# A change to a kernel

A Trainium2 kernel in Tile for eight cores. Each change is traced through the code before it is run; then its result is given, and at the end why.

## The inputs

From the reference program:

~~~python
D_MODEL = 2048
BATCH = 1
SEQ = 256
DEPTH = 1
EPS = 1e-6
N_BRANCH = 3
BRANCH_WIDTH = D_MODEL // 4
SGU_GROUPS = 8
SGU_GROUP_DIM = BRANCH_WIDTH // SGU_GROUPS
SGU_CHUNK = 128
MOBA_HEADS = 8
MOBA_HEAD_DIM = BRANCH_WIDTH // MOBA_HEADS
MOBA_BLOCK = 256
MOBA_TOPK = 3
MOBA_QBLOCK = 64
POOL_WINDOWS = (2, 4, 8, 16)
POOL_GROUPS = 4
POOL_GROUP_DIM = BRANCH_WIDTH // POOL_GROUPS
IN_SPLIT_POINTS = tuple(BRANCH_WIDTH * i for i in range(1, 7))
IN_WIDTH = 6 * BRANCH_WIDTH + N_BRANCH * D_MODEL
D_FF = 11 * D_MODEL // 4
CONV_WIDTH = 3
N_MOD = 6
kernel_name = "hybrid_sgu_moba_pool_block"
_first_inputs = setup_float32
_narrow_inputs = setup_float32
~~~

The reference program's inputs, by name, type and shape, before any split over the cores:

~~~text
x: bfloat16 [1, 256, 2048]
c: bfloat16 [1, 2048]
g_pre_mix: bfloat16 [1, 2048]
g_post_mix: bfloat16 [1, 2048]
g_pre_ffn: bfloat16 [1, 2048]
g_post_ffn: bfloat16 [1, 2048]
w_ada: bfloat16 [1, 2048, 12288]
b_ada: bfloat16 [1, 12288]
w_in: bfloat16 [1, 2048, 9216]
b_in: bfloat16 [1, 9216]
sgu_norm_g: bfloat16 [1, 512]
sgu_w: bfloat16 [1, 8, 128, 128]
sgu_b: bfloat16 [1, 8, 128]
pool_w: bfloat16 [1, 4, 128, 128]
pool_scale: bfloat16 [1, 512]
w_sgu_out: bfloat16 [1, 512, 2048]
w_moba_out: bfloat16 [1, 512, 2048]
w_pool_out: bfloat16 [1, 512, 2048]
w_out: bfloat16 [1, 2048, 2048]
w_up: bfloat16 [1, 2048, 11264]
w_conv: bfloat16 [1, 3, 11264]
b_conv: bfloat16 [1, 11264]
w_down: bfloat16 [1, 5632, 2048]
~~~

## The kernel

This version passes the check below.

~~~python
import ml_dtypes
import numpy as np
import concourse.bass as bass
from concourse import mybir
F32 = mybir.dt.float32
BF = mybir.dt.bfloat16
ACT = mybir.ActivationFunctionType
ALU = mybir.AluOpType
AX = mybir.AxisListType
EPS = 1e-6
ALL = ("core_a", "core_b", "hbm")
GROUPS = [list(range(8))]
def input_shard_spec():
    return {
        "w_sgu_out": (None, None, ALL),
        "w_moba_out": (None, None, ALL),
        "w_pool_out": (None, None, ALL),
        "w_out": (None, ALL, None),
        "w_down": (None, ALL, None),
        "sgu_w": (None, ALL, None, None),
        "sgu_b": (None, ALL, None),
        "sgu_norm_g": (None, ALL),
    }
def _const_tables():
    i = np.arange(128)
    ident = np.eye(128, dtype=np.float32)
    keep = (i[:, None] <= i[None, :]).astype(np.float32)
    k = np.arange(256)
    rel = k[None, :] - (128 + i[:, None])
    dist = np.where(rel <= 0, rel, -1e30).astype(np.float32)
    core = np.zeros((8, 128, 385), np.float32)
    for c in range(8):
        w = (2, 4, 8, 16)[c // 2]
        a = np.zeros((256, 256), np.float32)
        for tt in range(256):
            lo = max(tt + 1 - w, 0)
            a[lo : tt + 1, tt] = 1.0 / min(tt + 1, w)
        a -= np.eye(256, dtype=np.float32)
        core[c, :, 0:128] = a[0:128, 0:128]
        core[c, :, 128:256] = a[0:128, 128:256]
        core[c, :, 256:384] = a[128:256, 128:256]
        core[c, :, 384] = 2.0 ** -(c + 1)
    bf = ml_dtypes.bfloat16
    return ident.astype(bf), np.concatenate([keep, dist], axis=1).astype(bf), core.reshape(1024, 385).astype(bf)
def kernel(tc, ins, outs):
    nc = tc.nc
    V, S, G, T = nc.vector, nc.scalar, nc.gpsimd, nc.tensor
    ident_np, mask_np, core_np = _const_tables()
    ident_t = nc.inline_tensor(ident_np, name="own_ident_tbl")
    mask_t = nc.inline_tensor(mask_np, name="own_mask_tbl")
    core_t = nc.inline_tensor(core_np, name="own_core_tbl")
    x = ins["x"][0]
    w_ada, w_in, w_up, w_down = ins["w_ada"][0], ins["w_in"][0], ins["w_up"][0], ins["w_down"][0]
    b_in, b_ada = ins["b_in"][0], ins["b_ada"][0]
    with (
        tc.sbuf_pool(name="sb", bufs=1) as sb,
        tc.sbuf_pool(name="wk", bufs=2) as wk,
        tc.sbuf_pool(name="wr", bufs=6) as wr,
        tc.sbuf_pool(name="wf", bufs=6) as wf,
        tc.sbuf_pool(name="wc", bufs=6) as wc,
        tc.psum_pool(name="ps", bufs=8) as pp,
    ):
        def bank(shape, dt=F32, name="bank"):
            return pp.tile(shape, dt, name=name, tag="bank")
        chain, hold, win = [], [], [1150000]
        def load(out, in_, window=None):
            d = nc.sync.dma_start(out=out, in_=in_)
            size = 2 * int(np.prod(out.shape))
            window = window or win[0]
            i, total = len(chain), size
            while i and total + chain[i - 1][1] <= window:
                i -= 1
                total += chain[i][1]
            if i:
                tc.add_manual_dep(
                    d.ins, chain[i - 1][0].ins.name,
                    mybir.DependencyInfo(mybir.DependencyClass.Sync, mybir.DependencyReason.DATA),
                    reason="few loads in flight",
                )
            if hold:
                tc.add_manual_dep(
                    d.ins, hold.pop().ins.name,
                    mybir.DependencyInfo(mybir.DependencyClass.Sync, mybir.DependencyReason.DATA),
                    reason="exchange goes first",
                )
            chain.append((d, size))
            return d
        bigA = sb.tile([128, 4096], BF, name="bigA")
        bigB = sb.tile([128, 4096], BF, name="bigB")
        xg = bigA[:].rearrange("p (r f) -> p r f", r=8)
        rs = [bigA[:, 2048 * h : 2048 * h + 2048].rearrange("p (r f) -> p r f", r=8) for h in range(2)]
        y_r = [
            [bigB[:, 512 * (4 * h + b) : 512 * (4 * h + b) + 512].rearrange("p (i f) -> p i f", i=4) for b in range(3)]
            for h in range(2)
        ]
        h2g = [bigB[:, 2048 * h : 2048 * h + 2048].rearrange("p (r f) -> p r f", r=8) for h in range(2)]
        og = h2g
        modg1 = sb.tile([128, 8, 4], F32, name="modg1")
        modg2a = sb.tile([128, 8, 2], F32, name="modg2a")
        modg2b = sb.tile([128, 8, 4], F32, name="modg2b")
        modg3 = sb.tile([128, 8, 2], F32, name="modg3")
        st_r = [sb.tile([128, 8, 6], F32, name=f"st_r{h}") for h in range(2)]
        pr_r = [sb.tile([128, 8, 64], BF, name=f"pr_r{h}") for h in range(2)]
        outs_sh = [bigA, bigB, modg1, modg2a, modg2b, modg3, *st_r, *pr_r]
        wa1 = [wr.tile([128, 8, 256], BF, name=f"wa1_{i}", tag="ring") for i in range(4)]
        wb = [sb.tile([128, 8, 384], BF, name=f"wb{i}", tag=f"wb{i}") for i in range(2)]
        wgt = [[sb.tile([128, 8, 256], BF, name=f"wgt{b}{kk}", tag=f"big{2 * b + kk}") for kk in range(2)] for b in range(3)]
        wbr = [sb.tile([128, 4, 256], BF, name=f"wbr{b}") for b in range(2)]
        wpo = sb.tile([128, 4, 256], BF, name="wpo")
        wou = sb.tile([128, 2, 2048], BF, name="wou", tag="wou")
        hT = sb.tile([128, 16, 256], BF, name="hT", tag="hT")
        xo = sb.tile([128, 512], BF, name="xo")
        xres = [sb.tile([128, 256], BF, name=f"xres{h}") for h in range(2)]
        idt = sb.tile([128, 128], BF, name="idt")
        msk = sb.tile([128, 384], BF, name="msk")
        cort = sb.tile([128, 385], BF, name="cort")
        rows1 = sb.tile([128, 128], BF, name="rows1")
        rows2 = sb.tile([8, 704], BF, name="rows2")
        rows3 = sb.tile([9, 256], BF, name="rows3")
        sgw = sb.tile([128, 128], BF, name="sgw")
        plw = sb.tile([128, 4, 128], BF, name="plw")
        brow = sb.tile([1, 384], BF, name="brow")
        gbc = sb.tile([128, 64], BF, name="gbc")
        gp8 = sb.tile([8, 2, 256], BF, name="gp8")
        ident = idt[:]
        keep = msk[:, 0:128]
        dist = msk[:, 128:384]
        with tc.collective(replica_groups=GROUPS, shared_outs=[t[:] for t in outs_sh], sems=24) as cc, tc.manual_schedule():
            sem_i = [0]
            def send(pieces, dst, **pat):
                sem = cc.sems[sem_i[0]]
                sem_i[0] += 1
                total = 0
                for o, i in pieces:
                    total += cc.remote_dma_broadcast_einops(o, i, remote_sem=sem, **pat)
                cc.wait_inc(sem, total, acquire=[dst])
            def rows_of(ap):
                return ap.rearrange("(r p) -> r p", p=128)
            V.memset(rows1[:], 0.0)
            mhalf = sb.tile([128, 1], F32, name="mhalf")
            V.memset(mhalf[:], -0.5)
            ones = sb.tile([1, 128], BF, name="ones")
            V.memset(ones[:], 1.0)
            pid_sp = nc.sync.partition_id()
            first = sb.tile([1, 128], F32, name="first")
            S.activation(first[:], ones[:], ACT.Gelu_apprx_tanh)
            S.dma_start(out=idt[:], in_=ident_t[:, :])
            S.dma_start(out=rows1[0:16, :], in_=rows_of(ins["c"][0]))
            S.dma_start(out=wpo[:], in_=ins["w_pool_out"][0].rearrange("(g p) n -> p g n", p=128))
            S.dma_start(out=rows1[16:32, :], in_=rows_of(ins["g_pre_mix"][0]))
            S.dma_start(out=wbr[0][:], in_=ins["w_sgu_out"][0].rearrange("(p i) n -> p i n", i=4))
            G.dma_start(out=rows1[32:36, :], in_=rows_of(ins["pool_scale"][0]))
            G.dma_start(out=rows1[36:37, :], in_=ins["sgu_b"][0])
            nc.sync.dma_start(
                out=xo[:], in_=x[bass.ds(pid_sp * 32, 32), :].rearrange("t (q f) -> (t q) f", q=4)
            )
            def load_k(t, w, kk, col, n):
                for j in range(2):
                    r0 = 1024 * kk + 512 * j
                    load(
                        t[:, 4 * j : 4 * j + 4, :],
                        w[r0 : r0 + 512, bass.ds(pid_sp * n + col, n)].rearrange("(k p) n -> p k n", p=128),
                    )
            for kk in range(2):
                for m in range(2):
                    load_k(wa1[2 * kk + m], w_ada, kk, 2048 * m, 256)
            def load_up(i, js=(0, 1)):
                tags = {"A2": "wb0", "B2": "wb1", "A3": "hT", "B3": "wou"}
                for half, nm in ((0, "A"), (1, "B")):
                    key = f"{nm}{i}"
                    if key not in wu:
                        wu[key] = sb.tile([128, 4, 768 - 64 * half], BF, name="wu" + key, tag=tags.get(key, "wu" + key))
                for j in js:
                    for half, nm in ((0, "A"), (1, "B")):
                        r0 = 512 * i + 256 * j
                        load(
                            wu[f"{nm}{i}"][:, 2 * j : 2 * j + 2, 0:704],
                            w_up[r0 : r0 + 256, bass.ds(pid_sp * 704 + 5632 * half, 704)].rearrange(
                                "(k p) n -> p k n", p=128
                            ),
                        )
            def load_down():
                for i in range(6):
                    wd.append(sb.tile([128, 2048], BF, name=f"wd{i}", tag=f"big{i}"))
                load(wd[5][64:128, :], w_down[640:704, :])
                for i in range(5):
                    for n in range(2):
                        s = slice(1024 * n, 1024 * n + 1024)
                        load(wd[i][:, s], w_down[128 * i : 128 * i + 128, s])
                for kk in range(2):
                    t = wr.tile([128, 8, 256], BF, name=f"wa3_{kk}", tag="ring")
                    load_k(t, w_ada, kk, 2048 * 5, 256)
                    wa3.append(t)
            def load_mixer(after):
                hold.append(after)
                for kk in range(2):
                    load_k(wb[kk], w_in, kk, 0, 384)
                for b in range(3):
                    for kk in range(2):
                        load_k(wgt[b][kk], w_in, kk, 3072 + 2048 * b, 256)
                win[0] = 850000
                load(wbr[1][:], ins["w_moba_out"][0].rearrange("(p i) n -> p i n", i=4))
                for n in range(2):
                    for k in range(2):
                        load(
                            wou[:, k, 1024 * n : 1024 * n + 1024],
                            ins["w_out"][0, 128 * k : 128 * k + 128, 1024 * n : 1024 * n + 1024],
                        )
                for m in (2, 4, 3):
                    for kk in range(2):
                        t = wr.tile([128, 8, 256], BF, name=f"wa2_{m}{kk}", tag="ring")
                        load_k(t, w_ada, kk, 2048 * m, 256)
                        wa2.append(t)
            wu, wd, wa2, wa3 = {}, [], [], []
            pid_g = nc.gpsimd.partition_id()
            G.dma_start(out=rows3[0:6, :], in_=b_ada.rearrange("(m n) -> m n", m=6)[:, bass.ds(pid_g * 256, 256)])
            G.dma_start(
                out=rows3[6:9, :], in_=b_in[3072:9216].rearrange("(m n) -> m n", m=3)[:, bass.ds(pid_g * 256, 256)]
            )
            G.dma_start(out=rows1[40:56, :], in_=rows_of(ins["g_pre_ffn"][0]))
            pid_v = nc.vector.partition_id()
            grp = sb.tile([128, 48], F32, name="grp")
            V.tensor_reduce(grp[:, 0:16], ident.rearrange("p (t q) -> p t q", q=8), AX.X, ALU.add)
            V.tensor_reduce(grp[:, 16:48], ident.rearrange("p (t q) -> p t q", q=4), AX.X, ALU.add)
            blk = sb.tile([128, 16, 8], F32, name="blk")
            blk4 = sb.tile([128, 32, 4], F32, name="blk4")
            V.tensor_scalar(
                blk4[:], grp[:, 16:48].rearrange("p (t o) -> p t o", o=1).broadcast_to([128, 32, 4]), 1.0 / 2048.0, None, ALU.mult
            )
            V.tensor_scalar(
                blk[:], grp[:, 0:16].rearrange("p (t o) -> p t o", o=1).broadcast_to([128, 16, 8]), 1.0 / 2048.0, None, ALU.mult
            )
            perm = sb.tile([128, 128], BF, name="perm")
            V.tensor_copy(perm[:].rearrange("p (t q) -> p t q", q=8), ident.rearrange("p (q t) -> p t q", q=8))
            sel = sb.tile([8, 16, 8], BF, name="sel")
            V.tensor_copy(sel[:], idt[0:8, 0:8].rearrange("p (o q) -> p o q", o=1).broadcast_to([8, 16, 8]))
            def rstd_of(var_ap, name):
                ve = wk.tile([128, 1], F32, name="ve", tag="ve_" + name)
                V.tensor_scalar(ve[:], var_ap, EPS, None, ALU.add)
                r = wk.tile([128, 1], F32, name=name, tag=name)
                G.tensor_tensor(r[:], ve[:], mhalf[:], ALU.pow)
                return r
            def token_rstd(src, name, block, width):
                junk = wk.tile([128, width], BF, name="jk", tag="jk")
                s = wk.tile([128, 1], F32, name="s", tag="s_" + name)
                S.activation(junk[:], src, ACT.Square, accum_out=s[:])
                pm = bank([128, 1])
                T.matmul(pm[:], block, s[:], start=True, stop=True)
                return rstd_of(pm[:], name)
            r = token_rstd(xo[:], "rx", blk4[:].rearrange("p t q -> p (t q)"), 512)
            xn = sb.tile([128, 512], BF, name="xn")
            V.tensor_scalar(xn[:], xo[:], r[:, 0:1], None, ALU.mult)
            px = bank([128, 4, 128], BF)
            for i in range(4):
                T.transpose(px[:, i, :], xn[:, 128 * i : 128 * i + 128], ident)
            xs = sb.tile([128, 512], BF, name="xs")
            V.tensor_copy(
                xs[:].rearrange("p (q i t) -> p q i t", q=4, i=4), px[:].rearrange("p i (t q) -> p q i t", q=4)
            )
            behind = sb.tile([1, 1], BF, name="behind")
            G.tensor_copy(behind[:], wa1[2][0:1, 7, 0:1])
            send([(xg, xs[:])], xg, repeat="R p f -> S p R f")
            tp = bank([128, 128], BF)
            T.transpose(tp[:], rows1[:], ident)
            vec = sb.tile([128, 56], F32, name="vec")
            V.tensor_copy(vec[:], tp[:, 0:56])
            gpre, psc, sgb, gpre2 = vec[:, 16:32], vec[:, 32:36], vec[:, 36:37], vec[:, 40:56]
            th = sb.tile([128, 16], F32, name="th")
            S.activation(th[:], vec[:, 0:16], ACT.Tanh, scale=0.5)
            cnd = sb.tile([128, 16], F32, name="cnd")
            V.scalar_tensor_tensor(cnd[:], th[:], 1.0, vec[:, 0:16], ALU.add, ALU.mult)
            cond = sb.tile([128, 16], BF, name="cond")
            V.tensor_scalar(cond[:], cnd[:], 0.5, None, ALU.mult)
            t3 = bank([128, 2, 10], BF)
            for e in range(2):
                T.transpose(t3[:, e, 0:9], rows3[:, 128 * e : 128 * e + 128], idt[0:9, 0:9])
            vec3 = sb.tile([128, 9, 2], F32, name="vec3")
            V.tensor_copy(vec3[:].rearrange("p m e -> p e m"), t3[:, :, 0:9])
            bgh = sb.tile([128, 6], F32, name="bgh")
            V.tensor_scalar(bgh[:], vec3[:, 6:9, :].rearrange("p m e -> p (m e)"), 0.5, None, ALU.mult)
            for g in range(4):
                S.activation(wpo[:, g, :], wpo[:, g, :], ACT.Copy, scale=psc[:, g : g + 1])
            pb = [sb.tile([128, 22, 64], BF, name=f"pb{h}") for h in range(2)]
            G.dma_start(out=brow[:], in_=b_in[bass.ds(pid_g * 384, 384)].rearrange("(o n) -> o n", o=1))
            G.dma_start(out=cort[:], in_=core_t[bass.ds(pid_g * 128, 128), :])
            G.dma_start(out=gbc[:], in_=ins["sgu_norm_g"][0].rearrange("(o n) -> o n", o=1).broadcast_to([128, 64]))
            for h in range(2):
                G.memset(pb[h][:], 0.0)
            def warm_up(n):
                warm = bank([128, 256])
                for _ in range(n):
                    T.matmul(warm[:], ident, xs[:, 0:256], start=True, stop=True)
            def gemv(parts, dst, fill=()):
                pm = bank([128, 2 * len(parts)])
                last = (1, len(parts) - 1, 1, 7)
                for kk in range(2):
                    for i, (tiles, m) in enumerate(parts):
                        if fill:
                            warm_up(fill[2 * kk + i])
                        for e in range(2):
                            for k in range(8):
                                T.matmul(
                                    pm[:, 2 * i + e : 2 * i + e + 1],
                                    tiles[kk][:, k, 128 * e : 128 * e + 128],
                                    cond[:, 8 * kk + k : 8 * kk + k + 1],
                                    start=(kk, i, e, k) == (0, 0, 0, 0),
                                    stop=(kk, i, e, k) == last,
                                )
                for i, (tiles, m) in enumerate(parts):
                    d = V.tensor_tensor(dst[:, 2 * i : 2 * i + 2], pm[:, 2 * i : 2 * i + 2], vec3[:, m, :], ALU.add)
                return d
            ml1 = sb.tile([128, 4], F32, name="ml1")
            load_mixer(gemv([((wa1[0], wa1[2]), 0), ((wa1[1], wa1[3]), 1)], ml1, (0, 0, 5, 6)))
            send([(modg1[:], ml1[:])], modg1[:], repeat="R p f -> S p R f")
            for n in range(3):
                G.dma_start(
                    out=(msk, sgw, plw)[n][:],
                    in_=(mask_t[:, :], ins["sgu_w"][0, 0], ins["pool_w"][0].rearrange("g (p r) d -> (g p) r d", r=4))[n],
                )
            for n in range(2):
                G.dma_start(out=gp8[:, n, :], in_=ins[("g_post_mix", "g_post_ffn")[n]][0].rearrange("(q f) -> q f", q=8))
            for h in range(2):
                G.dma_start(
                    out=xres[h][:], in_=x[bass.ds(pid_g * 16 + 128 * h, 16), :].rearrange("t (q f) -> (t q) f", q=8)
                )
            G.dma_start(
                out=rows2[0:6, :],
                in_=ins["w_conv"][0].rearrange("v (a n) -> (v a) n", a=2)[:, bass.ds(pid_g * 704, 704)],
            )
            G.dma_start(
                out=rows2[6:8, :], in_=ins["b_conv"][0].rearrange("(a n) -> a n", a=2)[:, bass.ds(pid_g * 704, 704)]
            )
            warm_up(10)
            a1 = sb.tile([128, 8, 2], F32, name="a1")
            V.scalar_tensor_tensor(
                a1[:], modg1[:, :, 2:4], 1.0, gpre.rearrange("p (r e) -> p r e", e=2), ALU.add, ALU.mult
            )
            for j in range(16):
                o = hT[:, j, :].rearrange("p (r t) -> p r t", r=8)
                i = xg[:, :, 32 * j : 32 * j + 32]
                sc, sh = a1[:, j // 2, j % 2 : j % 2 + 1], modg1[:, j // 2, j % 2 : j % 2 + 1]
                if j % 3 == 1:
                    S.activation(o, i, ACT.Identity, bias=sh, scale=sc)
                else:
                    V.tensor_scalar(o, i, sc, sh, ALU.mult, ALU.add)
            sec = [sb.tile([128, 6, 64], BF, name=f"sec{h}") for h in range(2)]
            qT = sb.tile([64, 256], BF, name="qT")
            kT = sb.tile([64, 256], BF, name="kT")
            gu_g = [sb.tile([128, 64], F32, name=f"gug{h}") for h in range(2)]
            gu_b = [sb.tile([128, 64], F32, name=f"gub{h}") for h in range(2)]
            gvv = [sb.tile([128, 2, 64], F32, name=f"gvv{h}") for h in range(2)]
            rot = (pid_v * 6) % 8
            def project(h):
                tok = slice(128 * h, 128 * h + 128)
                pt = bank([128, 384])
                for k in range(16):
                    T.matmul(pt[:], hT[:, k, tok], wb[k // 8][:, k % 8, :], start=k == 0, stop=False)
                T.matmul(pt[:], ones[:], brow[:], start=False, stop=True)
                p6 = pt[:].rearrange("p (s n) -> p s n", n=64)
                V.tensor_copy(pb[h][:, bass.ds(rot + 8, 6), :], p6)
                V.tensor_copy(pb[h][:, bass.ds(rot, 6), :], p6)
                send(
                    [(pr_r[h][:], pb[h][:, 8:16, :].rearrange("p s f -> p (s f)"))], pr_r[h][:],
                    rearrange="R p (S f) -> S p R f",
                )
            def sections(h):
                for s in (1, 0, 2, 3, 5, 4):
                    V.tensor_copy(sec[h][:, s, :], pr_r[h][:, bass.ds((pid_v + 8 * s) // 6, 1), :].rearrange("p o f -> p (o f)"))
                    if s == 1:
                        S.activation(gvv[h][:, 1, :], sec[h][:, 1, :], ACT.Gelu_apprx_tanh)
                    if s == 0:
                        S.activation(gvv[h][:, 0, :], sec[h][:, 0, :], ACT.Gelu_apprx_tanh)
            def sgu_stats(h):
                st = sb.tile([128, 6], F32, name=f"st{h}")
                V.bn_stats(st[:], gvv[h][:, 1, :])
                send([(st_r[h][:], st[:])], st_r[h][:], repeat="R p f -> S p R f")
            def sgu_gates(h):
                V.tensor_tensor(gu_g[h][:], gvv[h][:, 0, :], gbc[:], ALU.mult)
                V.tensor_scalar(gu_b[h][:], gvv[h][:, 0, :], sgb, None, ALU.mult)
            def share_y(h, b, src):
                send([(y_r[h][b], src)], y_r[h][b], repeat="R (p i) f -> S (R p) i f", sizes={"i": 4, "p": 16})
            def qk(h):
                tok = slice(128 * h, 128 * h + 128)
                pq = bank([128, 128], BF)
                T.transpose(pq[:], sec[h][:, 2:4, :].rearrange("p s n -> p (s n)"), ident)
                V.tensor_scalar(qT[:, tok], pq[0:64, :], 0.125, None, ALU.mult)
                V.tensor_copy(kT[:, tok], pq[64:128, :])
            def pool_branch(h):
                po = bank([64, 128])
                if h == 0:
                    T.matmul(po[:], sec[0][:, 5, :], cort[:, 0:128], start=True, stop=True)
                else:
                    T.matmul(po[:], sec[0][:, 5, :], cort[:, 128:256], start=True, stop=False)
                    T.matmul(po[:], sec[1][:, 5, :], cort[:, 256:384], start=False, stop=True)
                yp = sb.tile([64, 128], BF, name=f"yp{h}")
                V.tensor_copy(yp[:], po[:])
                share_y(h, 2, yp[:])
            def moba_scores(h):
                n = 128 * (h + 1)
                sc = bank([128, 256])
                T.matmul(sc[:, 0:n], qT[:, 128 * h : 128 * h + 128], kT[:, 0:n], start=True, stop=True)
                lg = wf.tile([128, 256], F32, name="lg", tag="f1k")
                V.scalar_tensor_tensor(lg[:, 0:n], dist[:, 256 - n : 256], slope[:, 0:1], sc[:, 0:n], ALU.mult, ALU.add)
                mx = wk.tile([128, 1], F32, name="mx", tag="mx")
                V.tensor_reduce(mx[:], lg[:, 0:n], AX.X, ALU.max, negate=True)
                ex = wf.tile([128, 256], F32, name="ex", tag="f1k")
                sm = wk.tile([128, 1], F32, name="sm", tag="sm")
                S.activation(ex[:, 0:n], lg[:, 0:n], ACT.Exp, bias=mx[:, 0:1], accum_out=sm[:])
                return ex, sm
            def moba_probs(h, ex, sm):
                n = 128 * (h + 1)
                ri = wk.tile([128, 1], F32, name="ri", tag="ri")
                V.reciprocal(ri[:], sm[:])
                pr = wk.tile([128, 256], BF, name="pr", tag="pr")
                V.tensor_scalar(pr[:, 0:n], ex[:, 0:n], ri[:, 0:1], None, ALU.mult)
                ptp = bank([128, 2, 128], BF)
                for a in range(h + 1):
                    T.transpose(ptp[:, a, :], pr[:, 128 * a : 128 * a + 128], ident)
                pT = wk.tile([128, 2, 128], BF, name="pT", tag="pT")
                V.tensor_copy(pT[:, 0 : h + 1, :], ptp[:, 0 : h + 1, :])
                return pT
            def moba_values(h, pT):
                ov = bank([64, 128])
                for a in range(h + 1):
                    T.matmul(ov[:], sec[a][:, 4, :], pT[:, a, :], start=a == 0, stop=a == h)
                ym = sb.tile([64, 128], BF, name=f"ym{h}")
                V.tensor_copy(ym[:], ov[:])
                share_y(h, 1, ym[:])
            def sgu_norm(h):
                mv = wk.tile([128, 2], F32, name="mv", tag="mv")
                V.bn_aggr(mv[:], st_r[h][:].rearrange("p r f -> p (r f)"))
                r = rstd_of(mv[:, 1:2], "rv")
                vn = wk.tile([128, 64], BF, name="vn", tag="vn")
                V.tensor_scalar(vn[:], gvv[h][:, 1, :], mv[:, 0:1], r[:, 0:1], ALU.subtract, ALU.mult)
                return vn
            def sgu_mix(h, vn):
                mx = bank([128, 64])
                T.matmul(mx[:], sgT[:], vn[:], start=True, stop=True)
                y1 = wk.tile([128, 64], F32, name="y1", tag="y1")
                V.tensor_tensor(y1[:], mx[:], gu_g[h][:], ALU.mult)
                y2 = wk.tile([128, 64], BF, name="y2", tag="y2")
                V.tensor_tensor(y2[:], y1[:], gu_b[h][:], ALU.add)
                return y2
            def sgu_send(h, y2):
                yt = bank([64, 128], BF)
                T.transpose(yt[:], y2[:], ident)
                ys = sb.tile([64, 128], BF, name=f"ys{h}")
                V.tensor_copy(ys[:], yt[:])
                share_y(h, 0, ys[:])
            gt = [sb.tile([128, 2, 256], BF, name=f"gt{b}") for b in range(3)]
            def gate(b, c, h0=0, nh=2):
                tok = slice(128 * h0, 128 * (h0 + nh))
                pg = bank([128, 128 * nh])
                for k in range(16):
                    T.matmul(
                        pg[:], wgt[b][k // 8][:, k % 8, 128 * c : 128 * c + 128], hT[:, k, tok], start=k == 0, stop=k == 15
                    )
                S.activation(gt[b][:, c, tok], pg[:], ACT.Tanh, bias=bgh[:, 2 * b + c : 2 * b + c + 1], scale=0.5)
            plT = sb.tile([128, 4, 128], BF, name="plT")
            wpp = sb.tile([128, 4, 256], BF, name="wpp")
            sgT = sb.tile([128, 128], BF, name="sgT")
            slope = sb.tile([128, 1], F32, name="slope")
            def sgu_weights():
                tq = bank([128, 128], BF)
                T.transpose(tq[:], sgw[:], ident)
                V.tensor_tensor(sgT[:], tq[:], keep, ALU.mult)
            def pool_transposes():
                tl = bank([128, 4, 128], BF)
                for i in range(4):
                    T.transpose(tl[:, i, :], plw[:, i, :], ident)
                V.tensor_copy(plT[:], tl[:])
            def pool_weights():
                for i2 in range(2):
                    pw = bank([128, 2, 256])
                    for i in range(2):
                        for g in range(4):
                            T.matmul(
                                pw[32 * g : 32 * g + 32, i, :],
                                plT[:, 2 * i2 + i, 32 * g : 32 * g + 32],
                                wpo[:, g, :],
                                start=True,
                                stop=True,
                                tile_position=(0, 32 * g),
                            )
                    S.copy(wpp[:, 2 * i2 : 2 * i2 + 2, :], pw[:])
            mg = [sb.tile([128, 2, 128], BF, name=f"mg{h}") for h in range(2)]
            def merge(h):
                tok = slice(128 * h, 128 * h + 128)
                parts = []
                for b, w in enumerate((wbr[0], wbr[1], wpp)):
                    pb_ = bank([128, 2, 128])
                    for c in range(2):
                        for i in range(4):
                            T.matmul(
                                pb_[:, c, :], w[:, i, 128 * c : 128 * c + 128], y_r[h][b][:, i, :], start=i == 0, stop=i == 3
                            )
                    parts.append((pb_, wf.tile([128, 2, 128], F32, name=f"mg{b}", tag="f1k")))
                yield
                for b, (pb_, t) in enumerate(parts):
                    if b == 2:
                        yield
                    V.scalar_tensor_tensor(t[:], gt[b][:, :, tok], 1.0, pb_[:], ALU.add, ALU.mult)
                V.tensor_tensor(parts[0][1][:], parts[0][1][:], parts[1][1][:], ALU.add)
                yield
                V.tensor_tensor(mg[h][:], parts[0][1][:], parts[2][1][:], ALU.add)
                yield
            def partial_out(h, lhs, rhs, nk, scale, between=()):
                sbp = wk.tile([128, 2048], BF, name="sbp", tag="sbp")
                sem = cc.sems[sem_i[0]]
                sem_i[0] += 1
                total = 0
                for n in range(4):
                    po = bank([128, 512])
                    for k in range(nk):
                        T.matmul(po[:], lhs(k), rhs(k, n), start=k == 0, stop=k == nk - 1)
                    o = sbp[:, 512 * n : 512 * n + 512]
                    if n == 3:
                        S.activation(o[:, 0:256], po[:, 0:256], ACT.Copy, scale=scale)
                        d = V.tensor_scalar(o[:, 256:512], po[:, 256:512], scale, None, ALU.mult)
                    elif n % 2:
                        V.tensor_scalar(o, po[:], scale, None, ALU.mult)
                    else:
                        S.activation(o, po[:], ACT.Copy, scale=scale)
                    total += cc.remote_dma_broadcast_einops(
                        rs[h][32 * n : 32 * n + 32], o, remote_sem=sem,
                        rearrange="R (S t) (q f) -> S (q t) R f", sizes={"t": 16, "q": 2},
                    )
                    if n < len(between):
                        between[n]()
                cc.wait_inc(sem, total, acquire=[rs[h]])
                return d
            def w_out_half(h, between=()):
                return partial_out(h, lambda k: mg[h][:, k, :], lambda k, n: wou[:, k, 512 * n : 512 * n + 512], 2, 0.5, between)
            def spread(src, name):
                mb = wk.tile([128, 2, 16, 8], BF, name="mb", tag="mb")
                pb_ = bank([128, 2, 128])
                for e in range(2):
                    V.tensor_copy(mb[:, e], src[:, :, e].rearrange("p (o r) -> p o r", o=1).broadcast_to([128, 16, 8]))
                    T.matmul(pb_[:, e, :], mb[:, e].rearrange("p t r -> p (t r)"), ident, start=True, stop=True)
                return pb_[:].rearrange("p e d -> p (e d)")
            gpb = [sb.tile([128, 256], F32, name=f"gpb{i}") for i in range(2)]
            gg1, gg2 = gpb
            ml2a = sb.tile([128, 2], F32, name="ml2a")
            ml2b = sb.tile([128, 4], F32, name="ml2b")
            ml3 = sb.tile([128, 2], F32, name="ml3")
            cw = sb.tile([128, 44], F32, name="cw")
            def small_tables():
                for i in range(2):
                    pb_ = bank([128, 256])
                    T.matmul(pb_[:], sel[:].rearrange("p t q -> p (t q)"), gp8[:, i, :], start=True, stop=True)
                    S.copy(gpb[i][:], pb_[:])
                tw = bank([128, 6, 8], BF)
                for i in range(5):
                    T.transpose(tw[:, i, :], rows2[:, 128 * i : 128 * i + 128], idt[0:8, 0:8])
                T.transpose(tw[0:64, 5, :], rows2[:, 640:704], idt[0:8, 0:8])
                cw3 = cw[:].rearrange("p (v i) -> p v i", i=11)
                for a in range(2):
                    V.tensor_copy(cw3[:, :, 6 * a : 6 * a + 5], tw[:, 0:5, a::2].rearrange("p i v -> p v i"))
                    V.tensor_copy(cw3[64 * a : 64 * a + 64, :, 5], tw[0:64, 5, a::2])
            def reduced(r):
                py = bank([128, 256])
                for k in range(8):
                    T.matmul(py[:], perm[:], r[:, k, :], start=k == 0, stop=k == 7)
                return py
            blk_ = blk[:].rearrange("p t q -> p (t q)")
            x2 = [sb.tile([128, 256], F32, name=f"x2_{h}") for h in range(2)]
            def square_sum(src, name):
                junk = wk.tile([128, 256], BF, name="jk", tag="jk")
                s = wk.tile([128, 1], F32, name="s", tag="s_" + name)
                S.activation(junk[:], src, ACT.Square, accum_out=s[:])
                return s
            def token_mean(s, name):
                pm = bank([128, 1])
                T.matmul(pm[:], blk_, s[:], start=True, stop=True)
                return rstd_of(pm[:], name)
            hs_ready = {}
            def middle(h):
                py = reduced(rs[h])
                s = square_sum(py[:], "r1")
                yield
                r = token_mean(s, "r1")
                t = wf.tile([128, 256], F32, name="t1", tag="f1k")
                V.scalar_tensor_tensor(t[:], py[:], r[:, 0:1], gg1[:], ALU.mult, ALU.mult)
                V.tensor_tensor(x2[h][:], t[:], xres[h][:], ALU.add)
                s = square_sum(x2[h][:], "r2")
                yield
                r = token_mean(s, "r2")
                yield
                hb = wk.tile([128, 256], BF, name="hb", tag="hb")
                V.tensor_scalar(hb[:], x2[h][:], r[:, 0:1], None, ALU.mult)
                pt = bank([128, 2, 128], BF)
                for e in range(2):
                    T.transpose(pt[:, e, :], hb[:, 128 * e : 128 * e + 128], ident)
                yield
                hs = sb.tile([128, 256], BF, name=f"hs{h}")
                hs_ready[h] = V.tensor_copy(
                    hs[:].rearrange("p (e q t) -> p e q t", e=2, q=8), pt[:].rearrange("p e (t q) -> p e q t", q=8)
                )
                send([(h2g[h], hs[:])], h2g[h], repeat="R p f -> S p R f")
                yield
            a2 = sb.tile([128, 8, 2], F32, name="a2")
            h2T = sb.tile([128, 16, 256], BF, name="h2T")
            def modulate(h):
                for k in range(16):
                    q, e = k // 2, k % 2
                    o = h2T[:, k, 128 * h : 128 * h + 128].rearrange("p (r t) -> p r t", r=8)
                    i = h2g[h][:, :, 128 * e + 16 * q : 128 * e + 16 * q + 16]
                    sc, sh = a2[:, q, e : e + 1], modg2b[:, q, 2 + e : 3 + e]
                    if k % 3 == 1:
                        S.activation(o, i, ACT.Identity, bias=sh, scale=sc)
                    else:
                        V.tensor_scalar(o, i, sc, sh, ALU.mult, ALU.add)
            actT = sb.tile([128, 6, 256], BF, name="actT")
            G.memset(actT[0:64, 5, :], 0.0)
            zs = [sb.tile([128, 258], BF, name=f"zs{i}") for i in range(11)]
            for i in range(11):
                G.memset(zs[i][:, 0:2], 0.0)
            pz = []
            order = (5, 0, 6, 1, 7, 2, 8, 3, 9, 4, 10)
            slot = {t: i for i, t in enumerate(order)}
            def tails(i):
                for j in range(2):
                    G.tensor_copy(wu[f"A{i}"][:, 2 * j : 2 * j + 2, 704:768], wu[f"B{i}"][:, 2 * j : 2 * j + 2, 640:704])
            def up(h, i, tiles=order, js=(0, 1)):
                wl, wr_ = wu[f"A{i}"], wu[f"B{i}"]
                tok = slice(128 * h, 128 * h + 128)
                for t in tiles:
                    s = slot[t]
                    o = pz[h][s // 4][:, s % 4, :]
                    for kk in [2 * j + d for j in js for d in range(2)]:
                        k = 4 * i + kk
                        w = wl[:, kk, 128 * t : 128 * t + 128] if t < 6 else wr_[:, kk, 128 * t - 768 : 128 * t - 640]
                        T.matmul(
                            o, w, h2T[:, k, tok], start=k == 0 and s % 4 == 0, stop=k == 15 and s in (3, 7, 10)
                        )
            def conv(h, i):
                c0 = 128 * h
                p = pz[h][slot[i] // 4][:, slot[i] % 4, :]
                S.copy(zs[i][:, 2 + c0 : 130 + c0], p)
                acc = wc.tile([128, 128], F32, name="acc", tag="acc")
                S.activation(acc[:], p, ACT.Identity, bias=cw[:, 33 + i : 34 + i], scale=cw[:, 22 + i : 23 + i])
                V.scalar_tensor_tensor(
                    acc[:], zs[i][:, 1 + c0 : 129 + c0], cw[:, 11 + i : 12 + i], acc[:], ALU.mult, ALU.add
                )
                V.scalar_tensor_tensor(acc[:], zs[i][:, c0 : 128 + c0], cw[:, i : i + 1], acc[:], ALU.mult, ALU.add)
                return acc
            def glu(h, i, ga, va):
                tok = slice(128 * h, 128 * h + 128)
                gl = wk.tile([128, 128], F32, name="gl", tag="gl")
                if i == 5:
                    S.activation(gl[64:128, :], ga[0:64, :], ACT.Gelu_apprx_tanh)
                    G.tensor_tensor(actT[64:128, 5, tok], gl[64:128, :], ga[64:128, :], ALU.mult)
                else:
                    S.activation(gl[:], ga[:], ACT.Gelu_apprx_tanh)
                    G.tensor_tensor(actT[:, i, tok], gl[:], va[:], ALU.mult)
            def finish_up(h, chunks):
                acc, ready = {}, []
                for t in order:
                    for c in chunks:
                        up(h, c, (t,))
                    if slot[t] in (3, 7, 10):
                        for u in order[slot[t] // 4 * 4 : slot[t] + 1]:
                            acc[u] = conv(h, u)
                            while ready:
                                glu(h, *ready.pop())
                            if u == 5:
                                ready.append((5, acc[5], None))
                            elif u > 5:
                                ready.append((u - 6, acc[u - 6], acc[u]))
                while ready:
                    glu(h, *ready.pop())
            def run(*generators):
                for g in generators:
                    next(g)
            project(0)
            V.tensor_copy(slope[:], cort[:, 384:385])
            project(1)
            gate(0, 0, 0, 1)
            sections(0)
            sgu_stats(0)
            gate(0, 1, 0, 1)
            qk(0)
            pool_branch(0)
            sections(1)
            sgu_stats(1)
            gate(1, 0, 0, 1)
            ex0 = moba_scores(0)
            qk(1)
            pool_branch(1)
            sgu_gates(0)
            vn0 = sgu_norm(0)
            sgu_weights()
            gate(1, 1, 0, 1)
            gate(2, 0, 0, 1)
            y20 = sgu_mix(0, vn0)
            ex1 = moba_scores(1)
            pT0 = moba_probs(0, *ex0)
            gate(2, 1, 0, 1)
            sgu_send(0, y20)
            moba_values(0, pT0)
            sgu_gates(1)
            vn1 = sgu_norm(1)
            gate(0, 0, 1, 1)
            pT1 = moba_probs(1, *ex1)
            y21 = sgu_mix(1, vn1)
            pool_transposes()
            gate(0, 1, 1, 1)
            moba_values(1, pT1)
            sgu_send(1, y21)
            pool_weights()
            small_tables()
            m0, m1 = merge(0), merge(1)
            run(m0)
            gemv([((wa2[0], wa2[1]), 2)], ml2a)
            send([(modg2a[:], ml2a[:])], modg2a[:], repeat="R p f -> S p R f")
            run(m0, m0, m0)
            gate(1, 0, 1, 1)
            load_up(0, (0,))
            hold.append(w_out_half(0))
            load_up(0, (1,))
            load_up(1)
            gate(1, 1, 1, 1)
            gemv([((wa2[2], wa2[3]), 4), ((wa2[4], wa2[5]), 3)], ml2b)
            send([(modg2b[:], ml2b[:])], modg2b[:], repeat="R p f -> S p R f")
            V.tensor_tensor(gg1[:], spread(modg2a, "g1"), gg1[:], ALU.mult)
            gate(2, 0, 1, 1)
            mid0, mid1 = middle(0), middle(1)
            run(mid0)
            gate(2, 1, 1, 1)
            run(mid0, m1, m1, mid0, m1, mid0, m1, mid0)
            hold.append(hs_ready[0])
            load_up(2)
            load_up(3)
            load_down()
            w_out_half(1)
            V.scalar_tensor_tensor(
                a2[:], modg2b[:, :, 0:2], 1.0, gpre2.rearrange("p (r e) -> p r e", e=2), ALU.add, ALU.mult
            )
            G.memset(wd[5][0:64, :].bitcast(F32), 0.0)
            modulate(0)
            tails(0)
            warm_up(12)
            pz.append([bank([128, 4, 128]) for _ in range(3)])
            up(0, 0)
            tails(1)
            run(mid1)
            up(0, 1, js=(0,))
            run(mid1)
            tails(2)
            up(0, 1, js=(1,))
            up(0, 2, js=(0,))
            run(mid1, mid1)
            up(0, 2, js=(1,))
            run(mid1)
            tails(3)
            modulate(1)
            finish_up(0, (3,))
            pz.append([bank([128, 4, 128]) for _ in range(3)])
            up(1, 0)
            gemv([((wa3[0], wa3[1]), 5)], ml3)
            send([(modg3[:], ml3[:])], modg3[:], repeat="R p f -> S p R f")
            up(1, 1)
            finish_up(1, (2, 3))
            def down(h, between=()):
                tok = slice(128 * h, 128 * h + 128)
                def lhs(k):
                    return actT[:, k, tok]
                def rhs(k, n):
                    return wd[k][:, 512 * n : 512 * n + 512]
                partial_out(h, lhs, rhs, 6, 1.0, between)
            def finish(h):
                py = reduced(rs[h])
                s = square_sum(py[:], "r3")
                yield
                r = token_mean(s, "r3")
                yield
                t = wf.tile([128, 256], F32, name="t3", tag="f1k")
                V.scalar_tensor_tensor(t[:], py[:], r[:, 0:1], gg2[:], ALU.mult, ALU.mult)
                ob = wk.tile([128, 256], BF, name="ob", tag="ob")
                V.tensor_tensor(ob[:], t[:], x2[h][:], ALU.add)
                send([(og[h], ob[:])], og[h], repeat="R p f -> S p R f")
                nc.sync.dma_start(
                    out=outs[0][0, 128 * h : 128 * h + 128, :].rearrange("(r t) (q f) -> (t q) r f", t=16, q=8), in_=og[h]
                )
                yield
            fin0, fin1 = finish(0), finish(1)
            down(0)
            V.tensor_tensor(gg2[:], spread(modg3, "g2"), gg2[:], ALU.mult)
            down(1, (lambda: None, lambda: next(fin0), lambda: next(fin0), lambda: next(fin0)))
            warm_up(8)
            for _ in range(3):
                next(fin1)
~~~

## The check

Each version is built for the chip and then run in the instruction-level simulator with its race detector on. The run must end, and the outputs must be finite and agree with the reference within bounds. A version can fail by a data race, a semaphore race, a deadlock, NaN or inf, wrong values, a read of memory that it has not written, or a refusal by the build. The simulator fills memory that was never written with NaN and refuses most reads of bytes that still belong to an earlier tile. Tile gives a tile its slot at its first write; tiles of one tag take their slots in the order in which the code first writes them, while other ready work may be reordered; a deadlock over slots is found when the kernel is built.

## Change 1, to the kernel above

~~~diff
--- before.py
+++ after.py
@@ -146,9 +146,7 @@
             S.activation(first[:], ones[:], ACT.Gelu_apprx_tanh)
             S.dma_start(out=idt[:], in_=ident_t[:, :])
             S.dma_start(out=rows1[0:16, :], in_=rows_of(ins["c"][0]))
-            S.dma_start(out=wpo[:], in_=ins["w_pool_out"][0].rearrange("(g p) n -> p g n", p=128))
             S.dma_start(out=rows1[16:32, :], in_=rows_of(ins["g_pre_mix"][0]))
-            S.dma_start(out=wbr[0][:], in_=ins["w_sgu_out"][0].rearrange("(p i) n -> p i n", i=4))
             G.dma_start(out=rows1[32:36, :], in_=rows_of(ins["pool_scale"][0]))
             G.dma_start(out=rows1[36:37, :], in_=ins["sgu_b"][0])
             nc.sync.dma_start(
@@ -198,7 +196,8 @@
                 for b in range(3):
                     for kk in range(2):
                         load_k(wgt[b][kk], w_in, kk, 3072 + 2048 * b, 256)
-                win[0] = 850000
+                load(wpo[:], ins["w_pool_out"][0].rearrange("(g p) n -> p g n", p=128))
+                load(wbr[0][:], ins["w_sgu_out"][0].rearrange("(p i) n -> p i n", i=4))
                 load(wbr[1][:], ins["w_moba_out"][0].rearrange("(p i) n -> p i n", i=4))
                 for n in range(2):
                     for k in range(2):
@@ -728,7 +727,6 @@
             run(mid0)
             gate(2, 1, 1, 1)
             run(mid0, m1, m1, mid0, m1, mid0, m1, mid0)
-            hold.append(hs_ready[0])
             load_up(2)
             load_up(3)
             load_down()
@@ -757,10 +755,10 @@
             finish_up(0, (3,))
             pz.append([bank([128, 4, 128]) for _ in range(3)])
             up(1, 0)
+            up(1, 1)
+            finish_up(1, (2, 3))
             gemv([((wa3[0], wa3[1]), 5)], ml3)
             send([(modg3[:], ml3[:])], modg3[:], repeat="R p f -> S p R f")
-            up(1, 1)
-            finish_up(1, (2, 3))
             def down(h, between=()):
                 tok = slice(128 * h, 128 * h + 128)
                 def lhs(k):
~~~

### Trace

1. The diff in order.
   - Hunk 1a removes the ACT-queue DMA into `wpo` (`[128, 4, 256]` BF, pool `sb`).
   - Hunk 1b removes the ACT-queue DMA into `wbr[0]`, same shape.
   - Hunk 2 deletes `win[0] = 850000` and puts both loads in `load_mixer`, on the SP queue inside `chain`.
   - Hunk 3 deletes `hold.append(hs_ready[0])` before `load_up(2)`.
   - Hunk 4 moves the `ml3` gemv and the `modg3` send from between `up(1, 0)` and `up(1, 1)` to after `finish_up(1, (2, 3))`. It touches tag `ring`, one `bank` slot and one `cc.sems` entry.

2. `wbr[0]`: its only reader is `merge`, through `enumerate((wbr[0], wbr[1], wpp))`. The first `run(m0)` stands after `small_tables()`, far below `load_mixer(...)`. The new load writes all 4×256 columns of 128 partitions before any reader in code order. Tile orders the matmuls after the DMA, so this one closes.

3. `wpo`: which instructions touch it? There are three places. The load now sits in `load_mixer`. The scaling is `S.activation(wpo[:, g, :], wpo[:, g, :], ACT.Copy, scale=psc[:, g : g + 1])` for g = 0 to 3. The last is `wpo[:, g, :]` as rhs in `pool_weights`.

4. When does `load_mixer` run? It is only defined near the top. Its single call is `load_mixer(gemv([...], ml1, (0, 0, 5, 6)))`, after `bgh`, the scaling loop, the `pb` tiles, and the definitions of `warm_up` and `gemv`. The scaling loop is therefore traced first, and `tc.manual_schedule()` surrounds it all.

5. The scaling loop by hand.
   - g = 0 reads `wpo[:, 0, :]`, 256 bf16 on each of 128 partitions. Before this point nothing names `wpo` except its `sb.tile` line. The old writer, on the ACT queue ahead of `rows1[16:32]`, is gone.
   - g = 2 reads columns 512 to 767 of the tile, also without a writer.
   - g = 3 ends the same way.
   
   Could one iteration write what another reads? No: each g covers its own 256 columns, and input and output are the same slice. Every element is read before its first write.

6. Could Tile move the later DMA ahead of these reads? Dependencies follow the traced order, so the DMA writing `wpo` after an access to it becomes a write after read and write after write, and must wait for the four activations. The load cannot supply them. The `wpo` tile has its own tag in a `bufs=1` pool, so no earlier tile in that tag has filled it either. The read meets never-written bytes, which the simulator holds as NaN.

7. What would follow if the run went on? The DMA overwrites all 4 groups with unscaled `w_pool_out`. `pool_weights` then makes `wpp` without `psc`, so the pool branch is wrong by the factor `pool_scale`. The NaN would be wiped before the matmuls; wrong finite values would be the second symptom.

8. The chain: each new load is 2·128·4·256 = 262144 bytes, below the window of 1150000. The window only selects an earlier DMA in `chain` to wait on, and all such edges point backward. Keeping 1150000 merely lets more bytes fly, so no cycle arises.

9. `hold`: `load` pops an entry if one exists. The entry from `hold.append(w_out_half(0))` is popped by the first load in `load_up(0, (1,))`. At `load_up(2)` the list is now empty and `if hold:` is false. The lost edge was a pacing edge; the tiles' reuse of `wb0`, `wb1`, `hT` and `wou` keeps Tile's own release waits on their readers.

10. The moved gemv: `wa3` tiles take two `ring` slots, freed by `wa1`/`wa2` readers traced earlier, and no later `ring` tile waits on them. Its bank comes after `finish_up(1, ...)`, whose `conv` calls read all of `pz[1]`, so slots can be released. `up(1, 1)` and `finish_up` contain no send, hence `sem_i` order is unchanged. Counting sends: 2 + 2 + 2 + 6 up to the y shares, then modg2a, rs0, modg2b, h2g0, rs1, h2g1, modg3 make 19, and two rs and two og make 23, within `sems=24`. The reader `spread(modg3, "g2")` still comes after the send, behind `down(0)`.

11. Weighing: hunks 3 and 4 and the `wbr[0]` move close. The `wpo` move puts the only fill after the in-place scaling, on every schedule. The first thing met should be the ACT read of unwritten `wpo` at g = 0; the lost scale would come later as wrong values. The forecast is a failure by a read of never-written memory.

Verdict before the run: it reads memory that it has not written, or goes out of bounds (chance of passing: 2 in 100).

### Result

The version read memory that it had not written, or went out of bounds.

~~~text
concourse.bass_interp.WorkerFailure: Worker process crashed during simulation: 1 (exit code 1), 2 (exit code 1), 3 (exit code 1), 4 (exit code 1), 5 (exit code 1), 6 (exit code 1), 8 (exit code 1)
Worker 1 raised RuntimeError: Attempt to read data for sbuf tensor wpo_136 (id: 30) accessed memory that's uninitialized
(The other workers' errors are in this exception's `raised`, and on stderr.)
~~~

## Trying a fix

Steps 4 to 6 found this fault: worker 1's uninitialized `wpo_136` (id 30) is the tile of step 5's in-place scaling. The scaling must be traced after the load and before `pool_weights` reads `wpo`; opening `pool_weights` with it keeps the load's new place and delays ScalarE least.

~~~diff
--- before.py
+++ after.py
@@ -278,6 +278,4 @@
             bgh = sb.tile([128, 6], F32, name="bgh")
             V.tensor_scalar(bgh[:], vec3[:, 6:9, :].rearrange("p m e -> p (m e)"), 0.5, None, ALU.mult)
-            for g in range(4):
-                S.activation(wpo[:, g, :], wpo[:, g, :], ACT.Copy, scale=psc[:, g : g + 1])
             pb = [sb.tile([128, 22, 64], BF, name=f"pb{h}") for h in range(2)]
             G.dma_start(out=brow[:], in_=b_in[bass.ds(pid_g * 384, 384)].rearrange("(o n) -> o n", o=1))
@@ -470,4 +468,6 @@
                 V.tensor_copy(plT[:], tl[:])
             def pool_weights():
+                for g in range(4):
+                    S.activation(wpo[:, g, :], wpo[:, g, :], ACT.Copy, scale=psc[:, g : g + 1])
                 for i2 in range(2):
                     pw = bank([128, 2, 256])
~~~

The load now writes all of `wpo` first, the four activations scale it once, and the eight matmuls per bank read the result. `psc` is a view of `vec`, still live. The ACT queue may wait for the load, whose earlier loads need only buffers released before this point, so no cycle is seen. No tile or semaphore is added. The removed hold and the moved gemv remain the chief risk. Chance of passing: 90 in 100.

The patched version passed the check.

The run confirms that all of change 1, the late `wpo` load included, passes once the scaling opens `pool_weights`; it was not run on a chip. The patch cures the fault. It gives up the scaling's place ahead of the projections. The loop could also stand anywhere between the `load_mixer(...)` call and `pool_weights`. That the chosen place "delays ScalarE least" is untested.

## Why change 1 failed

The deciding rule is Tile's: dependencies follow the traced order, so a load traced later cannot feed an earlier read. In the kernel before the change, the ACT-queue DMA `S.dma_start(out=wpo[:], ...)` stood ahead of the loop, and Tile made the activations wait for it. That the reader in the message is the activation at g = 0 is likely, as the message gives no instruction. A chip would be harmed as well (not run), by the lost scale of step 7.

The trace in hindsight. Step 4, placing the call of `load_mixer` after the scaling loop, decided it, and step 5 found the read without a writer. The load size of 262144 bytes and the sends, 12 up to the y shares, 19 with `modg3` and 23 in all, hold when recounted. The patched version keeps both moved loads, the constant window, the dropped hold and the moved gemv, so its pass agrees with steps 2, 8, 9 and 10 in the simulator. The lost scale of step 7 was never reached in a run; the patched version does not have it, since its only load of `wpo` precedes the scaling.

To carry over. When a load moves into a helper function, find where the helper is called and check that no read of what it loads is traced before that call. If one is and nothing else wrote those bytes, the read finds them unwritten. If that read belongs to an in-place update, such as a scaling, the late load also erases the update's result.
